# A change to a kernel

A Trainium2 kernel in Tile for eight cores. Each change is traced through the code before it is run; then its result is given, and at the end why.

## The inputs

From the reference program:

~~~python
D_MODEL = 1024
BATCH = 1
SEQ = 2048
DEPTH = 1
CHUNK = 64
HEAD_DIM = 64
N_HEADS_A = 8
N_HEADS_B = 8
D_A = N_HEADS_A * HEAD_DIM
D_B = N_HEADS_B * HEAD_DIM
D_MIX = D_A + D_B
N_LEFT_CHUNKS = 8
BAND_CHUNKS = N_LEFT_CHUNKS + 1
REL_CLIP = 128
Q_BLOCK = 128
D_FF = 2816
CONV_WIDTH = 3
LN_EPS = 1e-5
DEEPNORM_ALPHA = (2.0 * DEPTH) ** 0.25
DEEPNORM_BETA = (8.0 * DEPTH) ** -0.25
PROJ_COLS = 3 * D_A + N_HEADS_A + 3 * D_B
SPLITS = (D_A, 2 * D_A, 3 * D_A, 3 * D_A + N_HEADS_A,
          3 * D_A + N_HEADS_A + D_B, 3 * D_A + N_HEADS_A + 2 * D_B)
kernel_name = "hymba_style_fox_chunkband_convffn_deepnorm"
_drawn_inputs = setup_float32
def setup_float32(seed: int = 0) -> dict:
    key = jax.random.key(0)
    ks = jax.random.split(key, 16)
    f32 = jnp.float32
    x = jax.random.normal(ks[0], (BATCH, SEQ, D_MODEL), f32)
    col_scale = np.ones((PROJ_COLS,), np.float32)
    col_scale[2 * D_A:3 * D_A] = DEEPNORM_BETA
    col_scale[SPLITS[5]:] = DEEPNORM_BETA
    w_in = jax.random.normal(ks[1], (DEPTH, D_MODEL, PROJ_COLS), f32) * (D_MODEL ** -0.5) * jnp.asarray(col_scale)
    b_forget = jax.random.uniform(ks[2], (DEPTH, N_HEADS_A), f32, 2.0, 5.0)
    rel_bias = jax.random.normal(ks[3], (DEPTH, N_HEADS_B, 2 * REL_CLIP + 1), f32) * 0.5
    w_out = jax.random.normal(ks[4], (DEPTH, D_MIX, D_MODEL), f32) * (D_MIX ** -0.5) * DEEPNORM_BETA
    ln1_g = 1.0 + 0.05 * jax.random.normal(ks[5], (DEPTH, D_MODEL), f32)
    ln1_b = 0.02 * jax.random.normal(ks[6], (DEPTH, D_MODEL), f32)
    w_up = jax.random.normal(ks[7], (DEPTH, D_MODEL, 2 * D_FF), f32) * (D_MODEL ** -0.5)
    conv_w = jax.random.normal(ks[8], (DEPTH, CONV_WIDTH, 2 * D_FF), f32) * (CONV_WIDTH ** -0.5)
    conv_b = 0.02 * jax.random.normal(ks[9], (DEPTH, 2 * D_FF), f32)
    w_down = jax.random.normal(ks[10], (DEPTH, D_FF, D_MODEL), f32) * (D_FF ** -0.5) * DEEPNORM_BETA
    ln2_g = 1.0 + 0.05 * jax.random.normal(ks[11], (DEPTH, D_MODEL), f32)
    ln2_b = 0.02 * jax.random.normal(ks[12], (DEPTH, D_MODEL), f32)
    return {"x": x, "w_in": w_in, "b_forget": b_forget, "rel_bias": rel_bias, "w_out": w_out,
            "ln1_g": ln1_g, "ln1_b": ln1_b, "w_up": w_up, "conv_w": conv_w, "conv_b": conv_b,
            "w_down": w_down, "ln2_g": ln2_g, "ln2_b": ln2_b}
def setup_float32(seed=0):
    import zlib
    import numpy as np
    out = dict(_drawn_inputs(seed))
    spreads = {}
    factors = {'rel_bias': 7.119, 'conv_b': 6.395, 'ln2_b': 2.892}
    for name, (base, spread) in spreads.items():
        noise = np.random.default_rng([zlib.crc32(name.encode()), seed]).standard_normal(out[name].shape)
        drawn = base * np.exp(spread * noise) if base else spread * noise
        out[name] = __import__('jax').numpy.asarray(drawn.astype(out[name].dtype))
    for name, factor in factors.items():
        out[name] = (out[name] * factor).astype(out[name].dtype)
    return out
def setup_inputs():
    return {k: jnp.asarray(v).astype(jnp.bfloat16) for k, v in setup_float32(0).items()}
~~~

## The kernel

This version passes the check below.

~~~python
import math
import numpy as np
import concourse.bass as bass
import concourse.tile as tile
from concourse import act_sets, mybir
from concourse.kernels.custom_comms.mesh import tile_mesh_allgather_device
from concourse.replica_groups import get_cc_xor_peer_info
F32 = mybir.dt.float32
BF = mybir.dt.bfloat16
I32 = mybir.dt.int32
AF = mybir.ActivationFunctionType
OP = mybir.AluOpType
ALPHA = 2.0 ** 0.25
EPS = 1e-5
GROUPS = [list(range(8))]
N_PAIR = 22
EARLY = 12
EXP_LN_SET = [s.name for s in act_sets.SETS].index("natural_log_exp_and_others")
AXES = ("core_a", "core_b", "hbm")
def input_shard_spec():
    return {
        "rel_bias": (None, AXES, None),
        "b_forget": (None, AXES),
    }
def kernel(tc, ins, outs):
    nc = tc.nc
    x = ins["x"][0]
    w_in = ins["w_in"][0]
    w_out = ins["w_out"][0]
    w_up = ins["w_up"][0]
    w_down = ins["w_down"][0]
    out = outs[0][0]
    pid = nc.partition_id()
    KB = 1024
    pools = []
    def pool(**kw):
        p = tc.tile_pool(**kw)
        pools.append(p)
        return p.__enter__()
    man = pool(name="man", bufs=1)
    cst = pool(name="cst", bufs=1)
    wk = pool(name="wk", bufs=2)
    sf = pool(name="sf", bufs=1)
    ps = pool(name="ps", bufs=1, space=bass.MemoryType.PSUM)
    xT = man.tile([128, 8, 2064], BF, name="xT", offset=0)
    wd_a = man.tile([128, 16, 1024], BF, name="wd_a", offset=0)
    wd_b = man.tile([128, 6, 1024], BF, name="wd_b", offset=33 * KB)
    base = 45 * KB
    QA = man.tile([128, 2048], BF, name="QA", offset=base)
    KA = man.tile([128, 2048], BF, name="KA", offset=base + 4 * KB)
    QB = man.tile([128, 2048], BF, name="QB", offset=base + 8 * KB)
    KBt = man.tile([128, 2048], BF, name="KBt", offset=base + 12 * KB)
    V = man.tile([128, 16, 130], BF, name="V", offset=base + 16 * KB)
    QAs, KAs, QBs, KBs = ([t[:, i * 512:(i + 1) * 512] for i in range(4)] for t in (QA, KA, QB, KBt))
    Vs = [V[:, 4 * i:4 * i + 4, :] for i in range(4)]
    base_p = base + 20 * KB + 256
    n_p = 4
    PAs = [man.tile([128, 16, 128], BF, name=f"PA{i}", offset=base_p + i * 5376) for i in range(n_p)]
    PBs = [man.tile([128, 5, 128], BF, name=f"PB{i}", offset=base_p + i * 5376 + 4096) for i in range(n_p)]
    def tl(t4, i):
        return t4[i // 4][:, (i % 4) * 128:(i % 4) * 128 + 128]
    n_late = N_PAIR - EARLY
    late_bytes = n_late * 4 * KB
    end_p = max(base_p + n_p * 5376, base + late_bytes)
    wu_late = [
        man.tile([128, 8, 2, 128], BF, name=f"wul{i}", offset=base + i * 4 * KB) for i in range(n_late)
    ]
    off = (end_p + 31) // 32 * 32
    wo = man.tile([128, 8, 1024], BF, name="wo", offset=off)
    every = man.tile([128, 8, 1024], BF, name="every", offset=off)
    off += 16 * KB
    wu_early = man.tile([128, 8, 2, EARLY * 128], BF, name="wue", offset=off)
    off += EARLY * 4 * KB
    wq = man.tile([128, 8, 128], BF, name="wq", offset=off)
    wk_ = man.tile([128, 8, 128], BF, name="wk_", offset=off + 2 * KB)
    wv = man.tile([128, 8, 129], BF, name="wv", offset=off + 4 * KB)
    rT = man.tile([128, 8, 130], F32, name="rT", offset=off)
    r2s = [man.tile([128, 1024], F32, name=f"r2f{b}", offset=off) for b in range(2)]
    off += 6176
    ident = cst.tile([128, 128], BF, name="ident")
    nc.gpsimd.memset(ident[:], 0.0)
    nc.gpsimd.affine_select(ident[:], ident[:], pattern=[[-1, 128]], compare_op=OP.not_equal, fill=1.0,
                            base=0, channel_multiplier=1)
    tri = cst.tile([128, 128], F32, name="tri")
    nc.gpsimd.memset(tri[:], 1.0)
    nc.gpsimd.affine_select(tri[:], tri[:], pattern=[[1, 128]], compare_op=OP.is_ge, fill=0.0,
                            base=0, channel_multiplier=-1)
    onesf = cst.tile([128, 128], F32, name="onesf")
    nc.gpsimd.memset(onesf[:], 1.0)
    ones_m = cst.tile([128, 128], BF, name="ones_m")
    nc.gpsimd.memset(ones_m[:], 1.0 / 1024.0)
    mhalf = cst.tile([128, 1], F32, name="mhalf")
    nc.gpsimd.memset(mhalf[:], -0.5)
    eps_t = cst.tile([128, 1], F32, name="eps_t")
    nc.gpsimd.memset(eps_t[:], EPS / (ALPHA * ALPHA))
    bias_n = sf.tile([128, 2176], BF, name="bias_n")
    nc.vector.memset(bias_n[:, 0:512], 0.0)
    nc.scalar.add_instruction(mybir.InstLoadActFuncSet(
        name=nc.get_next_instruction_name(), act_func_set_id=EXP_LN_SET, engine=mybir.EngineType.Activation))
    def wslice(c0, n, reg_mult):
        return w_in[:, bass.ds(pid * reg_mult + c0, n)].rearrange("(k p) c -> p k c", p=128)
    nc.scalar.dma_start(wq[:, :, 0:64], wslice(0, 64, 64))
    nc.scalar.dma_start(wk_[:, :, 0:64], wslice(512, 64, 64))
    nc.scalar.dma_start(wq[:, :, 64:128], wslice(1544, 64, 64))
    nc.scalar.dma_start(wk_[:, :, 64:128], wslice(2056, 64, 64))
    nc.scalar.dma_start(wv[:, :, 128:129], wslice(1536, 1, 1))
    nc.scalar.dma_start(wv[:, :, 0:64], wslice(1024, 64, 64))
    nc.scalar.dma_start(wv[:, :, 64:128], wslice(2568, 64, 64))
    nc.vector.memset(xT[:, :, 0:16], 0.0)
    for h in range(2):
        for kk in range(8):
            nc.sync.dma_start(xT[:, kk, 16 + h * 1024:16 + (h + 1) * 1024],
                              x[h * 1024:(h + 1) * 1024, kk * 128:(kk + 1) * 128], transpose=True)
    bfg = cst.tile([128, 1], BF, name="bfg")
    nc.gpsimd.dma_start(bfg[:], ins["b_forget"][0:1, 0:1].broadcast_to([128, 1]))
    rb_skew = nc.dram_tensor("rb_skew", [128, 400], BF)
    nc.gpsimd.dma_start(rb_skew[:, 0:257], ins["rel_bias"][0].broadcast_to([128, 257]))
    nc.gpsimd.dma_start(rb_skew[:, 257:384], ins["rel_bias"][0, 0:1, 0:127].broadcast_to([128, 127]))
    c_far = cst.tile([128, 1], BF, name="c_far")
    nc.gpsimd.dma_start(c_far[:], ins["rel_bias"][0, 0:1, 256:257].broadcast_to([128, 1]))
    bt_raw = cst.tile([128, 256], BF, name="bt_raw")
    nc.gpsimd.dma_start(bt_raw[:], bass.AP(rb_skew[:, :].tensor, 128, [[399, 128], [1, 256]]))
    BT = cst.tile([128, 256], F32, name="BT")
    nc.gpsimd.tensor_scalar(BT[:], bt_raw[:], c_far[:], None, OP.subtract)
    nc.gpsimd.affine_select(BT[:], BT[:], pattern=[[-1, 256]], compare_op=OP.is_ge, fill=0.0,
                            base=128, channel_multiplier=1)
    nc.gpsimd.memset(BT[64:128, 0:64], -30000.0)
    cwr = cst.tile([44, 4, 128], BF, name="cwr")
    nc.sync.dma_start(cwr[:, 0:3, :], ins["conv_w"][0].rearrange("j (t c) -> t j c", c=128))
    nc.sync.dma_start(cwr[:, 3, :], ins["conv_b"][0].rearrange("(t c) -> t c", c=128))
    lnr = cst.tile([8, 2, 128], BF, name="lnr")
    nc.sync.dma_start(lnr[:, 0, :], ins["ln1_g"][0].rearrange("(t c) -> t c", c=128))
    nc.sync.dma_start(lnr[:, 1, :], ins["ln1_b"][0].rearrange("(t c) -> t c", c=128))
    msk_np = np.ones((8, 128), np.float32)
    msk_np[0] = 0.0
    msk_t = nc.inline_tensor(msk_np, name="halo_mask")
    hmask = cst.tile([128, 1], F32, name="hmask")
    nc.sync.dma_start(hmask[:], msk_t[bass.ds(pid, 1), :].rearrange("a p -> p a"))
    g2 = cst.tile([128, 1024], BF, name="g2")
    b2 = cst.tile([128, 1024], BF, name="b2")
    big = []
    def load(dst, src):
        i = nc.sync.dma_start(dst, src)
        if len(big) >= 2:
            tc.add_manual_dep(i.ins, big[-2].ins.name,
                              mybir.DependencyInfo(mybir.DependencyClass.Sync, mybir.DependencyReason.DATA),
                              reason="pace")
        big.append(i)
    def load_up(f):
        for vg in range(2):
            c0 = vg * 2816 + f * 128
            src = w_up[:, c0:c0 + (256 if f < EARLY else 128)].rearrange("(k p) c -> p k c", p=128)
            if f < EARLY:
                load(wu_early[:, :, vg, f * 128:f * 128 + (256 if f < EARLY else 128)], src)
            else:
                load(wu_late[f - EARLY][:, :, vg, :], src)
    def load_down(f):
        t = wd_a[:, f:f + 2, :] if f < 16 else wd_b[:, f - 16:f - 14, :]
        load(t, w_down[f * 128:(f + 2) * 128, :].rearrange("(k p) c -> p k c", p=128))
    def load_first():
        for c in range(2):
            for hh in range(2):
                load(wo[hh * 64:(hh + 1) * 64, :, c * 512:(c + 1) * 512],
                     w_out[hh * 512:(hh + 1) * 512, c * 512:(c + 1) * 512].rearrange("(r p) c -> p r c", p=64))
        for f in range(0, 8, 2):
            load_up(f)
    def load_second():
        load(g2[:], ins["ln2_g"][0:1, :].broadcast_to([128, 1024]))
        load(b2[:], ins["ln2_b"][0:1, :].broadcast_to([128, 1024]))
        for f in range(0, 8, 2):
            load_down(f)
        for f in range(8, EARLY, 2):
            load_up(f)
            load_down(f)
        for f in range(12, N_PAIR, 2):
            load_down(f)
    cw = cst.tile([128, 4, 44], F32, name="cw")
    ln1 = cst.tile([128, 2, 8], F32, name="ln1")
    def param_transposes():
        cw_ps = ps.tile([128, 4, 64], BF, tag="o", bufs=2, name="cw_ps")
        for j in range(4):
            nc.tensor.transpose(cw_ps[:, j, 0:44], cwr[:, j, :], ident[0:44, 0:44])
        ln_ps = ps.tile([128, 2, 64], BF, tag="o", bufs=2, name="ln_ps")
        for j in range(2):
            nc.tensor.transpose(ln_ps[:, j, 0:8], lnr[:, j, :], ident[0:8, 0:8])
        nc.vector.tensor_scalar(cw[:, :, 0:22], cw_ps[:, :, 0:22], 1.0 / ALPHA, None, OP.mult)
        nc.vector.tensor_copy(cw[:, :, 22:44], cw_ps[:, :, 22:44])
        nc.vector.tensor_copy(ln1[:], ln_ps[:, :, 0:8])
    for i in range(4):
        nc.gpsimd.memset(Vs[i][:, :, 64:65], 1.0)
        nc.gpsimd.memset(Vs[i][:, :, 129:130], 1.0)
        nc.gpsimd.memset(QBs[i][0:64, :], 0.0)
    Fz = cst.tile([128, 16], F32, name="Fz")
    lf = cst.tile([128, 16], F32, name="lf")
    incl = cst.tile([128, 16], F32, name="incl")
    excl = cst.tile([128, 16], F32, name="excl")
    bff = cst.tile([128, 1], F32, name="bff")
    nc.vector.tensor_copy(bff[:], bfg[:])
    fq = cst.tile([128, 2, 70, 16], BF, name="fq")
    nc.vector.memset(fq[:, 0, :, :], 0.0)
    nc.vector.memset(fq[:, 0, 67:70, :], 1.0)
    nc.vector.memset(fq[:, 1, :, :], 0.0)
    nc.vector.memset(fq[:, 1, 64:67, :], -1.0)
    nident = cst.tile([128, 128], BF, name="nident")
    nc.vector.tensor_scalar(nident[:], ident[:], -1.0, None, OP.mult)
    ones16 = cst.tile([128, 16], F32, name="ones16")
    nc.vector.memset(ones16[:], 1.0)
    def qk_mm(i, kk, dq, dk):
        t0 = 16 + i * 512
        nc.tensor.matmul(dq[:], wq[:, kk, :], xT[:, kk, t0:t0 + 512], start=kk == 0, stop=kk == 7)
        nc.tensor.matmul(dk[:], wk_[:, kk, :], xT[:, kk, t0:t0 + 512], start=kk == 0, stop=kk == 7)
    def v_mm(t, kk, dst, first):
        t0 = 16 + t * 128
        nc.tensor.matmul(dst, xT[:, kk, t0:t0 + 128], wv[:, kk, 0:128], start=(kk == 0 and first), stop=kk == 7,
                         skip_group_check=True)
    def qk_out(i, dq, dk):
        nc.scalar.activation(QAs[i][0:64, :], dq[0:64, :], AF.Copy, scale=0.125)
        nc.vector.tensor_copy(KBs[i][:], dk[:])
        nc.scalar.activation(QBs[i][64:128, :], dq[64:128, :], AF.Copy, scale=0.125)
        nc.scalar.copy(KAs[i][0:64, :], dk[0:64, :])
    def v_out(t0, n, src):
        i, u = divmod(t0, 4)
        nc.vector.tensor_copy(Vs[i][:, u:u + n, :].rearrange("p t (a c) -> p t a c", a=2)[:, :, :, 0:64],
                              src.rearrange("p t (a c) -> p t a c", a=2))
    def f_mm(t, kk, dst):
        t0 = 16 + t * 128
        nc.tensor.matmul(dst[:, t % 8:t % 8 + 1], xT[:, kk, t0:t0 + 128], wv[:, kk, 128:129],
                         start=kk == 0 and t % 8 == 0, stop=kk == 7, skip_group_check=True)
    def proj_first():
        s_q = [ps.tile([128, 512], F32, tag="s", bufs=4, name=f"pq{c}") for c in range(2)]
        s_k = [ps.tile([128, 512], F32, tag="s", bufs=4, name=f"pk{c}") for c in range(2)]
        v_d = [ps.tile([128, 512], F32, tag="d", bufs=2, name=f"pv{c}") for c in range(2)]
        f0 = ps.tile([128, 8], F32, tag="o", bufs=2, name="f0")
        lag = 4
        for kk in range(8):
            for c in range(2):
                qk_mm(c, kk, s_q[c], s_k[c])
            if kk >= lag:
                for t in range(8):
                    f_mm(t, kk - lag, f0)
            if kk >= 6:
                for t in range(4):
                    v_mm(t, kk - 6, v_d[0][:, t * 128:(t + 1) * 128], t == 0)
        for kk in range(8 - lag, 8):
            for t in range(8):
                f_mm(t, kk, f0)
        nc.vector.tensor_scalar(Fz[:, 0:8], f0[:], bff[:], None, OP.add)
        for kk in range(2, 8):
            for t in range(4):
                v_mm(t, kk, v_d[0][:, t * 128:(t + 1) * 128], t == 0)
        for kk in range(4):
            for t in range(4):
                v_mm(4 + t, kk, v_d[1][:, t * 128:(t + 1) * 128], t == 0)
        cum_chain(0, 8)
        qk_out(0, s_q[0], s_k[0])
        v_out(0, 4, v_d[0][:].rearrange("p (t c) -> p t c", c=128))
        for kk in range(4, 8):
            for t in range(4):
                v_mm(4 + t, kk, v_d[1][:, t * 128:(t + 1) * 128], t == 0)
        qk_out(1, s_q[1], s_k[1])
        v_out(4, 4, v_d[1][:].rearrange("p (t c) -> p t c", c=128))
    def proj_quarter(i):
        dq = ps.tile([128, 512], F32, tag="d", bufs=2, name=f"pq{i}")
        dk = ps.tile([128, 512], F32, tag="d", bufs=2, name=f"pk{i}")
        for kk in range(8):
            qk_mm(i, kk, dq, dk)
        qk_out(i, dq, dk)
        for t0, n in ((0, 3), (3, 1)):
            v = ps.tile([128, 512], F32, tag="d", bufs=2, name=f"pv{i}{t0}")
            for t in range(n):
                x0 = 16 + (4 * i + t0 + t) * 128
                for kk in range(8):
                    nc.tensor.matmul(v[:, t * 129:(t + 1) * 129], xT[:, kk, x0:x0 + 128], wv[:, kk, :],
                                     start=kk == 0, stop=kk == 7)
            src = v[:, 0:n * 129].rearrange("p (t c) -> p t c", c=129)
            v_out(4 * i + t0, n, src[:, :, 0:128])
            c = 4 * i + t0
            nc.vector.tensor_scalar(Fz[:, c:c + n], src[:, :, 128], bff[:], None, OP.add)
    def cum_chain(c0, n):
        c = slice(c0, c0 + n)
        ab = wk.tile([128, n], F32, name=f"ab{n}", bufs=1)
        nc.scalar.activation(ab[:], Fz[:, c], AF.Abs)
        ex = wk.tile([128, n], F32, name=f"ex{n}", bufs=1)
        nc.scalar.activation(ex[:], ab[:], AF.Exp, scale=-1.0)
        lg = wk.tile([128, n], F32, name=f"lg{n}", bufs=1)
        nc.scalar.activation(lg[:], ex[:], AF.Ln, bias=1.0)
        nc.vector.scalar_tensor_tensor(lf[:, c], Fz[:, c], 0.0, lg[:], OP.min, OP.subtract)
        nc.vector.tensor_tensor_scan(incl[:, c], ones16[:, c], lf[:, c], incl[:, c0 - 1:c0] if c0 else 0.0, OP.mult, OP.add)
        nc.vector.tensor_tensor(excl[:, c], incl[:, c], lf[:, c], OP.subtract)
        c_ps = ps.tile([128, n], F32, tag="o", bufs=2, name="c_ps")
        nc.tensor.matmul(c_ps[:], tri[:], lf[:, c], start=True, stop=False)
        nc.tensor.matmul(c_ps[:], onesf[:], excl[:, c], start=False, stop=True)
        nc.vector.tensor_copy(fq[:, 0, 64, c], c_ps[:])
        r1 = wk.tile([128, n], F32, name=f"r1{n}", bufs=1)
        nc.vector.tensor_tensor(r1[:], c_ps[:], fq[:, 0, 64, c], OP.subtract)
        nc.vector.tensor_copy(fq[:, 0, 65, c], r1[:])
        nc.vector.tensor_tensor(fq[:, 0, 66, c], r1[:], fq[:, 0, 65, c], OP.subtract)
        nc.vector.tensor_copy(fq[:, 1, 67:70, c], fq[:, 0, 64:67, c])
    def augment(i):
        for a, dst, idn in ((0, QAs[i], ident), (1, KAs[i], nident)):
            aug = ps.tile([128, 512], F32, tag="o", bufs=2, name=f"aug{i}{a}")
            for t in range(4):
                nc.tensor.matmul(aug[0:70, t * 128:(t + 1) * 128], fq[:, a, :, i * 4 + t], idn[:],
                                 start=True, stop=True)
            if a == 0:
                nc.vector.tensor_copy(dst[64:70, :], aug[64:70, :])
            else:
                nc.scalar.copy(dst[64:70, :], aug[64:70, :])
    xres = cst.tile([128, 8, 2, 130], BF, name="xres")
    def take_residual(b):
        nc.gpsimd.tensor_copy(xres[:, :, b, :], xT[:, :, bass.ds(pid * 128 + (b * 1024 + 14), 130)])
    ys = [cst.tile([128, 8, 130], BF, name=f"ys{b}") for b in range(2)]
    yr = [cst.tile([128, 8, 130], BF, name=f"yr{b}") for b in range(2)]
    nc.vector.memset(ys[0][:, 0, 0:2], 0.0)
    recs = [cst.tile([128, 8, 2], F32, name=f"recs{b}") for b in range(2)]
    def attention(qt):
        qa = tl(QAs, qt)
        qb = tl(QBs, qt)
        PA = PAs[qt % n_p]
        PB = PBs[qt % n_p]
        for g in range(0, qt + 1, 4):
            n = min(4, qt + 1 - g)
            s = ps.tile([128, 512], F32, tag="s", bufs=4, name="sA")
            for i in range(n):
                kt = g + i
                nc.tensor.matmul(s[:, i * 128:(i + 1) * 128], tl(KAs, kt)[0:70, :], qa[0:70, :],
                                 start=True, stop=True)
            nc.scalar.activation(PA[:, g:g + n, :].rearrange("p a b -> p (a b)"), s[:, 0:n * 128], AF.Exp)
        nc.gpsimd.affine_select(PA[:, qt, :], PA[:, qt, :], pattern=[[1, 128]], compare_op=OP.is_ge, fill=0.0,
                                base=0, channel_multiplier=-1)
        kts = [qt - i for i in range(5) if qt - i >= 0]
        s = ps.tile([128, 512], F32, tag="s", bufs=4, name="sB")
        near = kts[:2]
        for i, kt in enumerate(near):
            nc.tensor.matmul(s[:, i * 128:(i + 1) * 128], tl(KBs, kt), qb,
                             start=True, stop=True)
        nn = len(near) * 128
        nc.vector.tensor_tensor(s[:, 0:nn], s[:, 0:nn], BT[:, 0:nn], OP.add)
        nc.scalar.activation(PB[:, 0:len(near), :].rearrange("p a b -> p (a b)"), s[:, 0:nn], AF.Exp)
        far = kts[2:]
        if far:
            s2 = ps.tile([128, 512], F32, tag="s", bufs=4, name="sB2")
            for i, kt in enumerate(far):
                nc.tensor.matmul(s2[:, i * 128:(i + 1) * 128], tl(KBs, kt), qb,
                                 start=True, stop=True)
            nc.scalar.activation(PB[:, 2:2 + len(far), :].rearrange("p a b -> p (a b)"), s2[:, 0:len(far) * 128], AF.Exp)
        if len(kts) == 5:
            nc.gpsimd.memset(PB[0:64, 4, 64:128], 0.0)
        o = ps.tile([128, 2, 128], F32, tag="d" if qt >= 12 else "o", bufs=2, name="o")
        for kt in range(qt + 1):
            nc.tensor.matmul(o[:, 0, 0:65], PA[:, kt, :], Vs[kt // 4][:, kt % 4, 0:65], start=kt == 0, stop=kt == qt)
        for i, kt in enumerate(kts):
            nc.tensor.matmul(o[:, 1, 0:65], PB[:, i, :], Vs[kt // 4][:, kt % 4, 65:130], start=i == 0, stop=i == len(kts) - 1)
        b, S = divmod(qt, 8)
        rec = recs[b][:, S, :].unsqueeze(2)
        nc.vector.reciprocal(rec, o[:, :, 64:65])
        y = wk.tile([128, 2, 64], BF, name="y")
        nc.vector.scalar_tensor_tensor(y[:], o[:, :, 0:64], 1.0 / ALPHA, rec.broadcast_to([128, 2, 64]),
                                       OP.mult, OP.mult)
        yt = ps.tile([128, 128], BF, tag="o", bufs=2, name="yt")
        nc.tensor.transpose(yt[:], y[:].rearrange("p a b -> p (a b)"), ident[:])
        nc.vector.tensor_copy(ys[b][:, S, 2:130], yt[:])
        if qt < 15:
            b1, S1 = divmod(qt + 1, 8)
            nc.vector.tensor_copy(ys[b1][:, S1, 0:2], yt[:, 126:128])
    R_LO, R_HI, NEG = 1e-20, 1e20, -1e30
    ENGS = [mybir.EngineType.PE, mybir.EngineType.Activation, mybir.EngineType.DVE, mybir.EngineType.Pool, mybir.EngineType.SP]
    bads = {}
    def count_unsafe(b):
        r = recs[b][:].rearrange("p a b -> p (a b)")
        lo = wk.tile([128, 16], F32, name="lo", bufs=1)
        nc.vector.tensor_scalar(lo[:], r, R_LO, None, OP.is_ge)
        cnt = wk.tile([128, 1], F32, name="cnt", bufs=1)
        nc.vector.scalar_tensor_tensor(lo[:], r, R_HI, lo[:], OP.is_le, OP.mult, accum_out=cnt[:])
        tot = ps.tile([1, 1], F32, tag="o", bufs=2, name="tot")
        nc.tensor.matmul(tot[:], cnt[:], onesf[:, 0:1], start=True, stop=True)
        bads[b] = cst.tile([1, 1], I32, name=f"bad{b}")
        nc.vector.tensor_scalar(bads[b][:], tot[:], -1.0, 2048.0, OP.mult, OP.add)
    def f32_halves(t):
        v = t[:].rearrange("p a b -> p (a b)").bitcast(F32)
        return v[:, 0:512], v[:, 512:1024]
    qa_c = sf.tile([128, 128], BF, name="qa_c")
    qb_c = sf.tile([128, 128], BF, name="qb_c")
    mx = sf.tile([128, 4], F32, name="mx")
    nm = sf.tile([128, 1], F32, name="nm")
    pos = sf.tile([128, 3, 16], F32, name="pos")
    lim = sf.tile([128, 3], F32, name="lim")
    rec_s = sf.tile([128, 2, 1], F32, name="rec_s")
    y_s = sf.tile([128, 2, 64], BF, name="y_s")
    def safe_batch(b):
        s_sb, msk = f32_halves(PAs[2])
        col, rest = f32_halves(PAs[3])
        near, identf = rest[:, 0:256], rest[:, 256:384]
        Pn = PAs[1]
        PT = PAs[0]
        if b == 1:
            nc.gpsimd.tensor_copy(cw[:, 3, :], cw[:, 3, :])
        nc.gpsimd.iota(col, pattern=[[1, 512]], base=0, channel_multiplier=0,
                       allow_small_or_imprecise_dtypes=True)
        for j, (cm, base_, extra) in enumerate(((1, 1, 0.0), (0, 64, 64.0), (0, -512, 64.0))):
            nc.gpsimd.iota(pos[:, j, :], pattern=[[128, 16]], base=base_, channel_multiplier=cm,
                           allow_small_or_imprecise_dtypes=True)
            if extra:
                nc.vector.tensor_scalar(pos[64:128, j, :], pos[64:128, j, :], extra, None, OP.add)
        nc.vector.tensor_copy(identf, ident[:])
        nats = []
        for i in range(2):
            t = ps.tile([128, 128], F32, tag="o", bufs=2, name="nat")
            nc.tensor.matmul(t[:], BT[:, i * 128:(i + 1) * 128], identf, start=True, stop=True)
            nats.append(t)
        for i in range(2):
            nc.vector.tensor_copy(near[:, (1 - i) * 128:(2 - i) * 128], nats[i][:])
        with tc.For_i(0, 8, 1) as iv:
            qt = iv + 8 * b
            nc.vector.tensor_copy(qa_c[0:70, :], QA[0:70, bass.ds(qt * 128, 128)])
            nc.vector.tensor_copy(qb_c[:], QB[:, bass.ds(qt * 128, 128)])
            nc.vector.memset(bias_n[:], 0.0)
            nc.vector.tensor_copy(bias_n[:, bass.ds(qt * 128, 256)], near)
            om = ps.tile([128, 512], F32, tag="o", bufs=2, name="o_s")
            o = om[:, 0:256].rearrange("p (a c) -> p a c", a=2)
            tp = om[:, 256:512].bitcast(BF).rearrange("p (a c) -> p a c", a=4)
            for a in range(2):
                def logits(g):
                    ks = slice(g * 512, (g + 1) * 512)
                    s_ = ps.tile([128, 512], F32, tag="o", bufs=2, name="s_n")
                    if a == 0:
                        nc.tensor.matmul(s_[:], qa_c[0:70, :], KA[0:70, ks], start=True, stop=True)
                    else:
                        nc.tensor.matmul(s_[:], qb_c[:], KBt[:, ks], start=True, stop=True)
                    nc.vector.tensor_scalar(lim[:], pos[:, :, bass.ds(qt, 1)].rearrange("p a b -> p (a b)"),
                                            -512.0 * g, None, OP.add)
                    nc.vector.tensor_scalar(msk, col, lim[:, a:a + 1], NEG, OP.is_ge, OP.mult)
                    nc.vector.tensor_tensor(s_sb, s_[:], msk, OP.add)
                    if a == 1:
                        nc.vector.tensor_scalar(msk, col, lim[:, 2:3], NEG, OP.is_lt, OP.mult)
                        nc.vector.tensor_tensor(s_sb, s_sb, msk, OP.add)
                        nc.vector.tensor_tensor(s_sb, s_sb, bias_n[:, 128 + g * 512:640 + g * 512], OP.add)
                for g in range(2 * b + 2):
                    logits(g)
                    nc.vector.tensor_reduce(mx[:, g:g + 1], s_sb, mybir.AxisListType.X, OP.max)
                nc.vector.tensor_reduce(nm[:], mx[:, 0:2 * b + 2], mybir.AxisListType.X, OP.max)
                nc.vector.tensor_scalar(nm[:], nm[:], -1.0, None, OP.mult)
                for g in range(2 * b + 2):
                    logits(g)
                    nc.scalar.activation(Pn[:, 4 * g:4 * g + 4, :].rearrange("p a b -> p (a b)"), s_sb, AF.Exp,
                                         bias=nm[:])
                    for j in range(4):
                        nc.tensor.transpose(tp[:, j, :], Pn[:, 4 * g + j, :], ident[:])
                    nc.vector.tensor_copy(PT[:, 4 * g:4 * g + 4, :], tp)
                for kt in range(8 * b + 8):
                    nc.tensor.matmul(o[:, a, 0:65], PT[:, kt, :], V[:, kt, a * 65:a * 65 + 65],
                                     start=kt == 0, stop=kt == 8 * b + 7)
            nc.vector.reciprocal(rec_s[:], o[:, :, 64:65])
            nc.vector.scalar_tensor_tensor(y_s[:], o[:, :, 0:64], 1.0 / ALPHA, rec_s[:].broadcast_to([128, 2, 64]),
                                           OP.mult, OP.mult)
            yt = ps.tile([128, 128], BF, tag="o", bufs=2, name="yt_s")
            nc.tensor.transpose(yt[:], y_s[:].rearrange("p a b -> p (a b)"), ident[:])
            nc.vector.tensor_copy(ys[b][:, bass.ds(iv, 1), 2:130].rearrange("p a b -> p (a b)"), yt[:])
        nc.vector.tensor_copy(ys[b][:, 1:8, 0:2], ys[b][:, 0:7, 128:130])
        if b == 0:
            nc.vector.tensor_copy(ys[1][:, 0, 0:2], ys[0][:, 7, 128:130])
        else:
            warm_gelu(y_s[:, 1, 63:64])
    def warm_gelu(src):
        dummy = wk.tile([128, 1], F32, name="dummy", bufs=1)
        nc.scalar.activation(dummy[:], src, AF.Gelu_apprx_tanh)
    def guard(b):
        n_bad = nc.values_load(bads[b][:], engines=ENGS, min_val=0, max_val=2048)
        with tc.If(n_bad > 0):
            safe_batch(b)
    def exchange(b):
        with tc.collective(replica_groups=GROUPS, shared_outs=[yr[b][:]], sems=1) as cc:
            (recv,) = cc.sems
            inc = cc.remote_dma_broadcast_einops(yr[b][:], ys[b][:], remote_sem=recv,
                                                 rearrange="R p S f -> S p R f")
            cc.wait_inc(recv, inc, acquire=[yr[b][:]])
    def rsqrt(dst, v, shape):
        sh = wk.tile(shape, I32, name=f"rs_i{shape[1]}", bufs=1)
        nc.vector.tensor_scalar(sh[:], v.bitcast(I32), 1, None, OP.logical_shift_right)
        yi = wk.tile(shape, I32, name=f"rs_y{shape[1]}", bufs=1)
        nc.vector.tensor_scalar(yi[:], sh[:], -1.0, float(0x5F3759DF), OP.mult, OP.add)
        cur = yi[:].bitcast(F32)
        for it in range(2):
            yield
            a = wk.tile(shape, F32, name=f"rs_a{shape[1]}", bufs=1)
            nc.vector.tensor_tensor(a[:], cur, cur, OP.mult)
            nc.vector.scalar_tensor_tensor(a[:], a[:], -0.5, v, OP.mult, OP.mult)
            nxt = dst if it == 1 else wk.tile(shape, F32, name=f"rs_n{shape[1]}{it}", bufs=1)[:]
            nc.vector.scalar_tensor_tensor(nxt, a[:], 1.5, cur, OP.add, OP.mult)
            cur = nxt
    EPS_S = EPS / (ALPHA * ALPHA)
    x1T = [cst.tile([128, 8, 130], BF, name=f"x1T{b}") for b in range(2)]
    def outproj_ln(b):
        rbf = wk.tile([128, 8, 130], BF, tag="rbf", name="rbf", bufs=1)
        for g in range(3):
            n = 3 if g < 2 else 2
            op = ps.tile([128, 3, 130], F32, tag="o", bufs=2, name="op")
            for i in range(n):
                m = g * 3 + i
                for R in range(8):
                    nc.tensor.matmul(op[:, i, :], wo[:, R, m * 128:(m + 1) * 128], yr[b][:, R, :],
                                     start=R == 0, stop=False)
                nc.tensor.matmul(op[:, i, :], ident[:], xres[:, m, b, :], start=False, stop=True)
            nc.scalar.copy(rT[:, g * 3:g * 3 + n, :], op[:, 0:n, :])
            nc.vector.tensor_copy(rbf[:, g * 3:g * 3 + n, :], op[:, 0:n, :])
            yield
        mean = ps.tile([128, 130], F32, tag="o", bufs=2, name="mean")
        for m in range(8):
            nc.tensor.matmul(mean[:], ones_m[:], rbf[:, m, :], start=m == 0, stop=m == 7)
        sq = wk.tile([128, 8, 130], BF, tag="rbf", name="sq", bufs=1)
        for h in range(2):
            hs = slice(4 * h, 4 * h + 4)
            nc.vector.tensor_tensor(rT[:, hs, :], rT[:, hs, :], mean[:].unsqueeze(1).broadcast_to([128, 4, 130]),
                                    OP.subtract)
            nc.scalar.activation(sq[:, hs, :], rT[:, hs, :], AF.Square)
            yield
        var = ps.tile([128, 130], F32, tag="o", bufs=2, name="var")
        for m in range(8):
            nc.tensor.matmul(var[:], ones_m[:], sq[:, m, :], start=m == 0, stop=m == 7)
        rstd = wk.tile([128, 130], F32, name="rstd", bufs=1)
        ve = wk.tile([128, 130], F32, name="ve", bufs=1)
        nc.scalar.activation(ve[:], var[:], AF.Ln, bias=eps_t[:])
        nc.scalar.activation(rstd[:], ve[:], AF.Exp, scale=-0.5)
        yield
        for h in range(2):
            hs = slice(4 * h, 4 * h + 4)
            nc.vector.tensor_tensor(rT[:, hs, :], rT[:, hs, :], rstd[:].unsqueeze(1).broadcast_to([128, 4, 130]),
                                    OP.mult)
            for m in range(4 * h, 4 * h + 4):
                if m % 2:
                    nc.gpsimd.tensor_scalar(x1T[b][:, m, :], rT[:, m, :], ln1[:, 0, m:m + 1], ln1[:, 1, m:m + 1],
                                            OP.mult, OP.add)
                else:
                    nc.vector.tensor_scalar(x1T[b][:, m, :], rT[:, m, :], ln1[:, 0, m:m + 1], ln1[:, 1, m:m + 1],
                                            OP.mult, OP.add)
            if h == 0:
                yield
        if b == 0:
            nc.vector.tensor_scalar(x1T[b][:, :, 0:2], x1T[b][:, :, 0:2], hmask[:], None, OP.mult)
    def outproj_ln_late(b):
        rbf = wk.tile([128, 8, 130], BF, tag="rbf", name="rbf", bufs=1)
        for g in range(3):
            n = 3 if g < 2 else 2
            op = ps.tile([128, 3, 130], F32, tag="o", bufs=2, name="op")
            for i in range(n):
                m = g * 3 + i
                for R in range(8):
                    nc.tensor.matmul(op[:, i, :], wo[:, R, m * 128:(m + 1) * 128], yr[b][:, R, :],
                                     start=R == 0, stop=False)
                nc.tensor.matmul(op[:, i, :], ident[:], xres[:, m, b, :], start=False, stop=True)
            nc.scalar.copy(rbf[:, g * 3:g * 3 + n, :], op[:, 0:n, :])
            nc.scalar.copy(rT[:, g * 3:g * 3 + n, :], op[:, 0:n, :])
            yield
        mean = ps.tile([128, 130], F32, tag="o", bufs=2, name="mean")
        for m in range(8):
            nc.tensor.matmul(mean[:], ones_m[:], rbf[:, m, :], start=m == 0, stop=m == 7)
        ms = wk.tile([128, 130], F32, tag="rs_a130", name="mean_s", bufs=1)
        nc.vector.tensor_copy(ms[:], mean[:])
        halves = [slice(0, 4), slice(4, 8)]
        for hs_ in halves:
            nc.gpsimd.tensor_tensor(rT[:, hs_, :], rT[:, hs_, :], ms[:].unsqueeze(1).broadcast_to([128, 4, 130]),
                                    OP.subtract)
        yield
        sq = wk.tile([128, 8, 130], BF, tag="rbf", name="sq", bufs=1)
        for hs_ in halves:
            yield
            nc.scalar.activation(sq[:, hs_, :], rT[:, hs_, :], AF.Square)
        yield
        var = ps.tile([128, 130], F32, tag="o", bufs=2, name="var")
        for m in range(8):
            nc.tensor.matmul(var[:], ones_m[:], sq[:, m, :], start=m == 0, stop=m == 7)
        ve = wk.tile([128, 130], F32, name="ve", bufs=1)
        nc.vector.tensor_scalar(ve[:], var[:], EPS_S, None, OP.add)
        rstd = wk.tile([128, 130], F32, name="rstd", bufs=1)
        yield from rsqrt(rstd[:], ve[:], [128, 130])
        for hs_ in halves:
            nc.gpsimd.tensor_tensor(rT[:, hs_, :], rT[:, hs_, :], rstd[:].unsqueeze(1).broadcast_to([128, 4, 130]),
                                    OP.mult)
            for m in range(hs_.start, hs_.start + 2):
                nc.gpsimd.tensor_scalar(x1T[b][:, m, :], rT[:, m, :], ln1[:, 0, m:m + 1], ln1[:, 1, m:m + 1],
                                        OP.mult, OP.add)
        yield
        yield
        yield
        for hs_ in halves:
            for m in range(hs_.start + 2, hs_.stop):
                nc.scalar.activation(x1T[b][:, m, :], rT[:, m, :], AF.Identity, scale=ln1[:, 0, m:m + 1],
                                     bias=ln1[:, 1, m:m + 1])
            yield
    def wup_tile(kk, vg, f):
        if f < EARLY:
            return wu_early[:, kk, vg, f * 128:(f + 1) * 128]
        return wu_late[f - EARLY][:, kk, vg, :]
    def wdn_tile(f, n):
        t = wd_a[:, f, :] if f < 16 else wd_b[:, f - 16, :]
        return t[:, n * 512:(n + 1) * 512]
    def load_late():
        for f in range(EARLY, N_PAIR):
            load_up(f)
    LAG = 4
    pieces = [slice(i * 256, i * 256 + 256) for i in range(4)]
    def peer(arm, r):
        return get_cc_xor_peer_info(arm.logical + r, r, node_id_4=arm.node_id_4).peer_dma_mask
    acc = {0: [], 1: []}
    hs = {}
    us = {}
    def residual(b):
        for n in range(2):
            acc[b].append(ps.tile([128, 512], F32, tag="do"[b], bufs=2, name=f"acc{b}{n}"))
            for m in range(4):
                nc.tensor.matmul(acc[b][n][:, m * 128:(m + 1) * 128], x1T[b][:, 4 * n + m, 2:130], ident[:],
                                 start=m == 0, stop=False, skip_group_check=True)
    def up(b, f, tag="s"):
        us[b, f] = {}
        for vg in (1, 0):
            u = ps.tile([128, 130], F32, tag=tag, bufs={"s": 4, "d": 2}[tag], name="vu"[vg] + "p")
            for kk in range(8):
                nc.tensor.matmul(u[:], wup_tile(kk, vg, f), x1T[b][:, kk, :], start=kk == 0, stop=kk == 7)
            us[b, f][vg] = u
    cv = {}
    def conv_start(st, vg):
        b, f = st
        t = wk.tile([128, 128], F32, name=f"cv{vg}", bufs=3)
        ch = vg * 22 + f
        nc.scalar.activation(t[:], us[st][vg][:, 2:130], AF.Identity, scale=cw[:, 2, ch:ch + 1],
                             bias=cw[:, 3, ch:ch + 1])
        cv[st, vg] = t
    def conv_tap(st, vg, j):
        b, f = st
        ch = vg * 22 + f
        t = cv[st, vg]
        nc.vector.scalar_tensor_tensor(t[:], us[st][vg][:, j:j + 128], cw[:, j, ch:ch + 1], t[:], OP.mult, OP.add)
    def gelu(st):
        ge = wk.tile([128, 128], F32, name="ge", bufs=3)
        nc.scalar.activation(ge[:], cv[st, 1][:], AF.Gelu_apprx_tanh)
        cv[st, 2] = ge
    def gate(st):
        h = wk.tile([128, 128], BF, name="h", bufs=6)
        nc.vector.tensor_tensor(h[:], cv[st, 0][:], cv[st, 2][:], OP.mult)
        hs[st] = h
    def conv(st, prev):
        conv_start(st, 1)
        conv_start(st, 0)
        conv_tap(st, 1, 1)
        if prev:
            gelu(prev)
            conv_tap(prev, 0, 0)
        conv_tap(st, 1, 0)
        if prev:
            gate(prev)
        conv_tap(st, 0, 1)
    def conv_end(st):
        gelu(st)
        seen = wk.tile([128, 1], F32, name="seen", bufs=1)
        nc.vector.tensor_copy(seen[:], cv[st, 2][:, 0:1])
        conv_tap(st, 0, 0)
        gate(st)
    def down(b, f):
        if f == 0:
            residual(b)
        h = hs.pop((b, f))
        for n in range(2):
            nc.tensor.matmul(acc[b][n][:], h[:], wdn_tile(f, n), start=False, stop=f == N_PAIR - 1,
                             skip_group_check=True)
    def ffn_all():
        steps = [(b, f) for b in range(2) for f in range(N_PAIR)]
        ahead = 3
        warm_gelu(recs[1][:, 7, 1:2])
        for i, st in enumerate(steps[:ahead]):
            up(*st, tag="s" if i < 2 else "d")
        guard(1)
        exchange(1)
        load_late()
        ln_parts = outproj_ln_late(1)
        norm_parts = norm_first()
        with tc.manual_schedule(engines=set(ENGS[:4])):
            for i, st in enumerate(steps):
                if i >= ahead:
                    up(*st)
                conv(st, steps[i - 1] if i else None)
                if i >= LAG:
                    down(*steps[i - LAG])
                if i >= 7:
                    next(ln_parts, None)
                if i >= N_PAIR + LAG - 1:
                    next(norm_parts, None)
            conv_end(steps[-1])
            dummy = wk.tile([128, 1], F32, name="dummy", bufs=1)
            nc.scalar.copy(dummy[:], hs[steps[-1]][:, 0:1])
            nc.scalar.activation(dummy[:], dummy[:], AF.Sqrt, scale=0.0, bias=eps_t[:])
            for st in steps[-LAG:]:
                down(*st)
    def moments(b):
        st = wk.tile([128, 2, 6], F32, name="st")
        for n in range(2):
            nc.vector.bn_stats(st[:, n, :], acc[b][n][:])
        mv = wk.tile([128, 2], F32, name="mv")
        nc.vector.bn_aggr(mv[:], st[:].rearrange("p a b -> p (a b)"))
        return mv
    def rows(b):
        return out[b * 1024:(b + 1) * 1024, :].rearrange("(r p) f -> p r f", p=128)
    ot = wk.tile([128, 1024], BF, name="ot", bufs=1)
    ot1 = yr[0][:].rearrange("p a b -> p (a b)")[:, 0:1024]
    def norm_first():
        r2 = r2s[0]
        st = wk.tile([128, 2, 6], F32, name="st")
        for n in range(2):
            nc.vector.bn_stats(st[:, n, :], acc[0][n][:])
            yield
            yield
        mv = wk.tile([128, 2], F32, name="mv")
        nc.vector.bn_aggr(mv[:], st[:].rearrange("p a b -> p (a b)"))
        rstd = wk.tile([128, 1], F32, name="rstd2")
        nc.vector.tensor_scalar(rstd[:], mv[:, 1:2], EPS_S, None, OP.add)
        nc.gpsimd.tensor_tensor(rstd[:], rstd[:], mhalf[:], OP.pow)
        yield
        yield
        nb = wk.tile([128, 1], F32, name="nb")
        nc.vector.scalar_tensor_tensor(nb[:], mv[:, 0:1], -1.0, rstd[:], OP.mult, OP.mult)
        for n in range(4):
            ns = slice(n * 256, (n + 1) * 256)
            nc.scalar.activation(r2[:, ns], acc[0][n // 2][:, n % 2 * 256:n % 2 * 256 + 256], AF.Identity,
                                 scale=rstd[:], bias=nb[:])
            yield
        nc.gpsimd.tensor_tensor(r2[:], r2[:], g2[:], OP.mult)
        nc.gpsimd.tensor_tensor(ot[:], r2[:], b2[:], OP.add)
        tile_mesh_allgather_device(tc, every[:], ot[:], "R p f -> S p R f", replica_groups=GROUPS)
        nc.sync.dma_start(rows(0), every[:])
    def norm_last():
        r2 = r2s[1]
        with tc.manual_schedule(engines={mybir.EngineType.DVE}):
            mv = moments(1)
            rstd = wk.tile([128, 1], F32, name="rstd2")
            nc.scalar.activation(rstd[:], mv[:, 1:2], AF.Sqrt, bias=eps_t[:])
            for i, p in enumerate(pieces):
                a = acc[1][p.start // 512][:, p.start % 512:p.start % 512 + p.stop - p.start]
                nc.vector.scalar_tensor_tensor(r2[:, p], a, mv[:, 0:1], g2[:, p], OP.subtract, OP.mult)
                if i == 0:
                    nc.vector.reciprocal(rstd[:], rstd[:])
                nc.vector.scalar_tensor_tensor(ot1[:, p], r2[:, p], rstd[:], b2[:, p], OP.mult, OP.add)
        with tc.collective(replica_groups=GROUPS, shared_outs=[every[:]], sems=len(pieces)) as cc:
            for arm in tc.SwitchCoreId([mybir.EngineType.Pool]):
                rank = arm.logical % 8
                if rank == 0:
                    cc.wait_entry_barrier(synchronizes=[])
                    total = sum(peer(arm, r).bit_count() for r in range(1, 8))
                    for n, p in enumerate(pieces):
                        cc.wait_inc(cc.sems[n], total, acquire=[every[:, 1:8, p]])
                    continue
                to = get_cc_xor_peer_info(arm.logical, rank, node_id_4=arm.node_id_4)
                for n, p in enumerate(pieces):
                    cc.remote_dma(every[:, rank, p], ot1[:, p], remote_sem=cc.sems[n],
                                  pid=to.peer_pid, routing_id=to.peer_routing_id, dma_engine_mask=to.peer_dma_mask)
        for n in range(2):
            nc.scalar.dma_start(rows(1)[:, 0, n * 512:(n + 1) * 512], ot1[:, n * 512:(n + 1) * 512])
        for p in pieces:
            nc.sync.dma_start(rows(1)[:, 1:8, p], every[:, 1:8, p])
    with tc.manual_schedule(engines={mybir.EngineType.PE}):
        warm = ps.tile([128, 512], F32, tag="o", bufs=2, name="warm")
        for _ in range(16):
            nc.tensor.matmul(warm[:], ones_m[:], bias_n[:, 0:512], start=True, stop=True)
        proj_first()
    load_first()
    take_residual(0)
    augment(0)
    augment(1)
    for qt in range(8):
        attention(qt)
    count_unsafe(0)
    proj_quarter(2)
    guard(0)
    exchange(0)
    cum_chain(8, 4)
    augment(2)
    take_residual(1)
    load_second()
    param_transposes()
    proj_quarter(3)
    attention(8)
    cum_chain(12, 4)
    attention(9)
    augment(3)
    attention(10)
    for _ in outproj_ln(0):
        pass
    for qt in range(11, 16):
        attention(qt)
    count_unsafe(1)
    ffn_all()
    norm_last()
    for p in reversed(pools):
        p.__exit__(None, None, None)
~~~

## The check

Each version is built for the chip and then run in the instruction-level simulator with its race detector on. The run must end, and the outputs must be finite and agree with the reference within bounds. A version can fail by a data race, a semaphore race, a deadlock, NaN or inf, wrong values, a read of memory that it has not written, or a refusal by the build. The simulator fills memory that was never written with NaN and refuses most reads of bytes that still belong to an earlier tile. Tile gives a tile its slot at its first write; tiles of one tag take their slots in the order in which the code first writes them, while other ready work may be reordered; a deadlock over slots is found when the kernel is built.

## Change 1, to the kernel above

~~~diff
--- before.py
+++ after.py
@@ -70,6 +70,7 @@
     every = man.tile([128, 8, 1024], BF, name="every", offset=off)
     off += 16 * KB
     wu_early = man.tile([128, 8, 2, EARLY * 128], BF, name="wue", offset=off)
+    every1 = man.tile([128, 8, 1024], BF, name="every1", offset=off)
     off += EARLY * 4 * KB
     wq = man.tile([128, 8, 128], BF, name="wq", offset=off)
     wk_ = man.tile([128, 8, 128], BF, name="wk_", offset=off + 2 * KB)
@@ -738,23 +739,23 @@
                 if i == 0:
                     nc.vector.reciprocal(rstd[:], rstd[:])
                 nc.vector.scalar_tensor_tensor(ot1[:, p], r2[:, p], rstd[:], b2[:, p], OP.mult, OP.add)
-        with tc.collective(replica_groups=GROUPS, shared_outs=[every[:]], sems=len(pieces)) as cc:
+        with tc.collective(replica_groups=GROUPS, shared_outs=[every1[:]], sems=len(pieces)) as cc:
             for arm in tc.SwitchCoreId([mybir.EngineType.Pool]):
                 rank = arm.logical % 8
                 if rank == 0:
                     cc.wait_entry_barrier(synchronizes=[])
                     total = sum(peer(arm, r).bit_count() for r in range(1, 8))
                     for n, p in enumerate(pieces):
-                        cc.wait_inc(cc.sems[n], total, acquire=[every[:, 1:8, p]])
+                        cc.wait_inc(cc.sems[n], total, acquire=[every1[:, 1:8, p]])
                     continue
                 to = get_cc_xor_peer_info(arm.logical, rank, node_id_4=arm.node_id_4)
                 for n, p in enumerate(pieces):
-                    cc.remote_dma(every[:, rank, p], ot1[:, p], remote_sem=cc.sems[n],
+                    cc.remote_dma(every1[:, rank, p], ot1[:, p], remote_sem=cc.sems[n],
                                   pid=to.peer_pid, routing_id=to.peer_routing_id, dma_engine_mask=to.peer_dma_mask)
         for n in range(2):
             nc.scalar.dma_start(rows(1)[:, 0, n * 512:(n + 1) * 512], ot1[:, n * 512:(n + 1) * 512])
         for p in pieces:
-            nc.sync.dma_start(rows(1)[:, 1:8, p], every[:, 1:8, p])
+            nc.sync.dma_start(rows(1)[:, 1:8, p], every1[:, 1:8, p])
     with tc.manual_schedule(engines={mybir.EngineType.PE}):
         warm = ps.tile([128, 512], F32, tag="o", bufs=2, name="warm")
         for _ in range(16):
~~~

### Trace

1. The hunks, in order.
 - Hunk 1 adds `every1`, [128, 8, 1024] BF (16 KiB per partition), at the `off` of `wu_early`.
 - Hunk 2 moves the last collective to `every1`: its `shared_outs`, the four `wait_inc` acquires, the `remote_dma` destinations, and the source of the four `nc.sync` stores to `rows(1)[:, 1:8, p]`.
 - `cc.sems`, the pieces, PSUM tags and `ot1` are unchanged.

2. Space and overlap. `wu_early` is 8*2*1536*2 = 49152 bytes, exactly `EARLY * 4 * KB`. `every1` takes its first 16384 bytes. `wq`, `rT` and `r2s` start 49152 bytes above `off`, so `r2s[1]`, live in `norm_last`, is not touched. No pool growth occurs. This closes.

3. Are the up weights still read when peers write? The last reader of `wu_early` is `up(1, 11)`, step 22+11 = 33 of `ffn_all`. `norm_last` is written after the whole loop. The new tile must wait for the release of `wu_early`, and the collective names `every1` in `shared_outs`, as `every` is claimed over `wo`. The receiving core's readiness therefore follows its matmul reads. `up(1, 12)` onward uses `wu_late`, elsewhere. No unordered write is found here.

4. Can the two collectives now disturb each other? `norm_first` starts at i = 25. Its yields are 4 for the statistics, 2 after the power and 4 for the activations, so the allgather is emitted at i = 35, into `every`. The last collective has its own four `cc.sems` and now another destination. The old write-after-read edge on `nc.sync.dma_start(rows(0), every[:])` is no longer needed, since `every` is not rewritten. No increment changes target semaphore.

5. Who writes `every1`, on which core? In the arm with `rank == 0`, the code waits and then does `continue`; it sends nothing. `total` sums mask bits over r = 1..7 of `get_cc_xor_peer_info(arm.logical + r, r, ...)`, the senders whose XOR peer is core 0.
 - Core 1 takes rank 1: 1 XOR 1 = 0, and writes `every1[:, 1, p]` on core 0.
 - Core 4 writes `every1[:, 4, p]` on core 0.
 - Core 7 has 7 XOR 7 = 0 and writes `every1[:, 7, p]` on core 0.

 So this is a gather to core 0, not an allgather. Cores 1 to 7 receive nothing.

6. On core 0, are all bytes read also written? The pieces are columns 0:256, 256:512, 512:768 and 768:1024. Each arrives for slots 1..7, and each is acquired before the store. Slot 0 is unwritten, but `rows(1)[:, 0, ...]` comes from `ot1`. Core 0 closes cleanly.

7. What do cores 1 to 7 read? The stores `nc.sync.dma_start(rows(1)[:, 1:8, p], every1[:, 1:8, p])` lie outside `SwitchCoreId`, so all eight cores run them. Before the change they read `every`, which `tile_mesh_allgather_device(tc, every[:], ot[:], ...)` had filled in slots on every core. Those were first-half values, irrelevant in an output of cores 1 to 7 but written under the name `every`. After the change, is there any writer of `every1` on core 3? No allgather targets it, no local instruction writes it, and the remote writes all go to core 0. `acquire` stands only in the rank 0 arm and moves no bytes.

8. What lies in those bytes on core 3? `every1[:, 1:8, :]` spans bytes 2048 to 16383 above `off`. In `wu_early` each (kk, vg) row is 3072 bytes, so the range covers the end of kk = 0, vg = 0 through part of kk = 2, vg = 1. These were loaded by `load_up(f)` for f = 0, 2, ..., 10. They are finite weights, so NaN is not the symptom. They belong to the earlier tile `wu_early`, and no write under `every1` replaced them. The first piece's store, columns 0:256 of slots 1..7, is exactly the read of an earlier tile's bytes that the simulator refuses.

9. Does declaring `shared_outs=[every1[:]]` count as a write on each core? The printed lines leave the helper's body out. It lets peers write the tile; nothing shown fills it on cores 1 to 7. The Trainium skill does not say otherwise. This is the remaining doubt.

10. Weighing: the overlay, barrier order and core 0's data flow hold. The fault forecast is the stale read of `every1[:, 1:8, p]` on cores 1 to 7, present on every schedule. Were it tolerated, core 0's output would be right, so wrong values are unlikely. The forecast is a refused read of another tile's data.

Verdict before the run: it reads memory that it has not written, or goes out of bounds (chance of passing: 17 in 100).

### Result

The version read memory that it had not written, or went out of bounds.

~~~text
concourse.bass_interp.WorkerFailure: Worker process crashed during simulation: 2 (exit code 1), 3 (exit code 1), 4 (exit code 1), 5 (exit code 1), 6 (exit code 1), 7 (exit code 1), 8 (exit code 1)
Worker 2 raised RuntimeError: Attempt to read data for sbuf tensor every1_145 (id: 35) accessed memory that's potentially conflicting with
- wue_144 (line 72, id: 34)
(The other workers' errors are in this exception's `raised`, and on stderr.)
~~~

## Trying a fix

Steps 7 and 8 found it: workers 2 to 8 fit cores 1 to 7, and worker 2 reads `every1_145` (id 35) over bytes still owned by `wue_144` (id 34, line 72). A local write of `every1` on every core, ahead of the collective's claim, has to come first.

~~~diff
--- before.py
+++ after.py
@@ -740,4 +740,5 @@
                     nc.vector.reciprocal(rstd[:], rstd[:])
                 nc.vector.scalar_tensor_tensor(ot1[:, p], r2[:, p], rstd[:], b2[:, p], OP.mult, OP.add)
+        nc.gpsimd.memset(every1[:], 0.0)
         with tc.collective(replica_groups=GROUPS, shared_outs=[every1[:]], sems=len(pieces)) as cc:
             for arm in tc.SwitchCoreId([mybir.EngineType.Pool]):
~~~

The memset runs on all eight cores and takes the bytes of `wu_early` after its last matmul, so the later stores on cores 1 to 7 read zeros. Core 0 needs the peers' pieces to land after its memset; the claim in `shared_outs` should order them behind its entry barrier, as for `every` before. No space, semaphore or total changes. The remaining risk is that ordering, or a second fault hidden by the first crash. Chance of passing: 86 in 100.

The patched version passed the check.

The run confirms that a local write of `every1` ahead of the claim ends the refused read; it was not run on a chip. The memset fills the whole tile, though the `nc.sync` stores never read slot 0. It only quiets the check: cores 1 to 7 still store bytes that are no result, now zeros, and core 0's come from peers as before. Confining those stores to core 0 is the place left to mend; it was not run. It would leave cores 1 to 7 no read of `every1`, so "has to come first" in the try is too strong.

## Why change 1 failed

The deciding rule, that a read of an earlier tile's bytes is refused, comes from the stated check and the message; naming a tile in `shared_outs` did not count as a write of it. Before the change `tile_mesh_allgather_device` had filled `every` on each core. On a chip cores 1 to 7 would likely store finite stale weights, in copies the check does not depend on; only the checker objects.

The trace in hindsight. Step 7 decided it. One wording is false: step 5, "the code waits", taken of `cc.wait_inc`. That call only declares the count by default, and core 0's later read of the acquired slice waits; the finding is unchanged. The recounts hold: 49152 and 16384 bytes, last `wu_early` use at step 33, allgather at i = 35, byte 16383 in kk = 2, vg = 1. The message settles the doubt of step 9. Step 3's ordering of peer writes behind the weight reads also leans on that helper. The failing run does not test it, and the patched version passes with a memset added after the loop.

To carry over. When a collective that delivers to one core is moved to a new buffer, check on every core that runs a later read outside the core switch that the bytes read are written there first, by a local or a remote write, since the old buffer may have been filled by an earlier collective. Otherwise keep the read off that core.
